# A change to a kernel

A Trainium2 kernel in raw Bass. Each change is traced through the code before it is run; then its result is given, and at the end why.

## The inputs

From the reference program:

~~~python
D_MODEL = 1024
BATCH = 1
SEQ = 256
DEPTH = 1
N_MIXERS = 2
N_ATTN_LAYERS = (DEPTH + N_MIXERS - 1) // N_MIXERS
N_FOURIER_LAYERS = DEPTH // N_MIXERS
N_DIFF_HEADS = 8
DIFF_HEAD_DIM = D_MODEL // N_DIFF_HEADS // 2
DIFF_V_DIM = 2 * DIFF_HEAD_DIM
Q_BLOCK = 128
N_FOURIER_GROUPS = 4
FOURIER_GROUP_DIM = D_MODEL // N_FOURIER_GROUPS
N_EXPERT_GROUPS = 4
EXPERTS_PER_GROUP = 4
N_EXPERTS = N_EXPERT_GROUPS * EXPERTS_PER_GROUP
EXPERT_TOP_K = 2
D_EXPERT = D_MODEL // 2
N_ADA = 6
ADA_INIT_SCALE = 0.5
EPS = 1e-6
N_ATTN_HEADS = 8
ATTN_HEAD_DIM = 64
KV_LATENT = 256
N_IDX_HEADS = 8
IDX_HEAD_DIM = 32
TOPK_MAX = 256
N_RWKV_HEADS = 8
RWKV_HEAD_DIM = 64
DECAY_LORA = 64
AAA_LORA = 64
GATE_LORA = 160
N_GROUPS = 4
EXPERTS_PER_GROUP_2 = 8
N_EXPERTS_2 = N_GROUPS * EXPERTS_PER_GROUP_2
D_EXPERT_2 = 512
TOP_K_EXPERTS = 2
NORM_EPS = 1e-6
GN_EPS = 64e-5
ATTN_W = N_ATTN_HEADS * ATTN_HEAD_DIM
RWKV_W = N_RWKV_HEADS * RWKV_HEAD_DIM
IDX_Q_W = N_IDX_HEADS * IDX_HEAD_DIM
def setup_inputs(seed=0):
    out = dict(first_inputs(seed))
    for name, value in second_inputs(seed + 1).items():
        if name != "x":
            out[name + "_2"] = value
    return out
def setup_inputs(seed=0):
    import zlib
    import numpy as np
    out = dict(_drawn_inputs(seed))
    spreads = {}
    factors = {'norm_mix': 6.666,
     'norm_ffn': 4.158,
     'attn_lam_q1': 3.155,
     'attn_lam_k1': 102.712,
     'attn_lam_q2': 6.639,
     'attn_lam_k2': 8.0,
     'attn_subln': 4.716,
     'router_group_b': 8.0,
     'router_expert_b': 7.964,
     'mix_norm_g_2': 4.313,
     'kv_norm_g_2': 28.621,
     'q_norm_g_2': 30.375,
     'k_norm_g_2': 32.938,
     'rwkv_w2_2': 5.41,
     'rwkv_a0_2': 7.459,
     'rwkv_k_k_2': 200.0,
     'rwkv_k_a_2': 8.0,
     'rwkv_ln_w_2': 200.0,
     'rwkv_ln_b_2': 197.439,
     'moe_norm_g_2': 14.388,
     'router_expert_bias_2': 32.474,
     'rwkv_w0_2': 2.686}
    for name, (base, spread) in spreads.items():
        noise = np.random.default_rng([zlib.crc32(name.encode()), seed]).standard_normal(out[name].shape)
        drawn = base * np.exp(spread * noise) if base else spread * noise
        out[name] = __import__('jax').numpy.asarray(drawn.astype(out[name].dtype))
    for name, factor in factors.items():
        out[name] = (out[name] * factor).astype(out[name].dtype)
    return out
~~~

## The kernel

This version passes the check below. Parts that the changes do not touch are left out, as marked.

~~~python
import math
from contextlib import ExitStack
import numpy as np
import concourse.bass as bass
from concourse import mybir
F32 = mybir.dt.float32
I32 = mybir.dt.int32
ALU = mybir.AluOpType
ACT = mybir.ActivationFunctionType
X = mybir.AxisListType.X
P = 128
S = 256
D = 1024
NT = S // P
KC = D // P
EPS = 1e-6
CELL = 4096
SLOTS = 64
ROUNDS = S // SLOTS
# ... lines 20 to 32 left out
def build(nc, inp, out, debug=None, until=99):
    ctx = ExitStack()
    with ctx:
# ... lines 36 to 38 left out
        def sem(name):
            if name not in sems:
                sems[name] = nc.alloc_semaphore(name)
            return sems[name]
# ... lines 43 to 59 left out
        v_step = chain(nc.vector, "v_chain")
# ... lines 61 to 64 left out
        tmp = sb("tmp", CELL)
# ... lines 66 to 69 left out
        ident = sb("ident", P)
        ones = sb("ones", P)
        before = sb("before", P)
# ... lines 73 to 89 left out
        ps = [ctx.enter_context(nc.psum_tensor(f"ps{i}", [P, 512], F32)) for i in range(8)]
        x3 = x_sb[:, :].rearrange("p (t d) -> p t d", t=NT)
# ... lines 92 to 112 left out
        def load_perm(sp):
            vectors = (inp["norm_ffn"][0], inp["ada_b"][0, 3 * D:4 * D], inp["ada_b"][0, 4 * D:5 * D],
                       inp["moe_norm_g_2"][0], inp["ada_b_2"][0, 3 * D:4 * D], inp["ada_b_2"][0, 4 * D:5 * D])
            for i, src in enumerate(vectors):
                sp.dma_start(colsP[:, i * KC:(i + 1) * KC], src.rearrange("(p c) -> p c", c=KC)).then_inc(
# ... lines 118 to 191 left out
        def load_gate_bias(sp, dst):
            for i, m in enumerate((2, 5)):
                sp.dma_start(dst[:, i * D:(i + 1) * D], inp["ada_b_2"][0:1, m * D:(m + 1) * D]).then_inc(sem("g2_bias"), 16)
        def gate_row2(pe, i, bank):
            n = i % 2 * 512
            pe.wait_ge(sem("g2_summed"), 1)
            pe.matmul(bank[:, :], ones[:, :], g_b[:, i // 2, n:n + 512], start=True, stop=True).then_inc(sem("g2_psum"), 1)
        def gate_out2(act, i, bank):
            act.wait_ge(sem("g2_psum"), i + 1)
            act.activation(g_b[:, i // 2, i % 2 * 512:(i % 2 + 1) * 512], bank[:, :], ACT.Copy).then_inc(sem("g2_out"), 1)
# ... lines 202 to 212 left out
        def ada_columns(pe, vecs, bank, name, chunks=None, perm=False):
# ... lines 214 to 221 left out
        def vec_ready(eng, m):
            i = 4 * m + 3
            eng.wait_ge(sem(f"ada_used{ada_turn(i)}"), ada_earlier(i) + 1)
# ... lines 225 to 276 left out
        def hT_vector(v, n):
            for c in HT_VECTOR:
                v.wait_ge(sem("hT_psum"), 4 * n + c // 2 + 1)
                dst, src, scale, shift = hT_args(n, c)
                v.tensor_scalar(dst, src, scale, shift, ALU.mult, ALU.add).then_inc(sem("hT_done_v"), 1)
        def hT_scalar(act, n):
            act.wait_ge(sem("modc_ready"), (1, 2, 3, 4)[n])
            for c in HT_SCALAR:
                act.wait_ge(sem("hT_psum"), 4 * n + c // 2 + 1)
                dst, src, scale, shift = hT_args(n, c)
                act.activation(dst, src, ACT.Identity, scale=scale, bias=shift).then_inc(sem("hT_done_a"), 1)
# ... lines 288 to 338 left out
        def start_sync(sp):
# ... lines 340 to 343 left out
            sp.dma_start(x3, inp["x"][0].rearrange("(t p) d -> p t d", p=P)).then_inc(sem("x_loaded"), 16)
# ... lines 345 to 351 left out
            for name, n in ROWS_B:
                src = inp[name]
                src = src.rearrange("a h d -> (a h d)") if name == "rwkv_r_k_2" else src.rearrange("a n -> (a n)")
                sp.dma_start(rowsB[stB[name]:stB[name] + n, :], src.rearrange("(r n) -> r n", n=P)).then_inc(
# ... lines 356 to 366 left out
            for i, name in enumerate(("attn_lam_q1", "attn_lam_k1", "attn_lam_q2", "attn_lam_k2")):
                sp.dma_start(lam_in[:, i, :], inp[name][0:1, :].broadcast_to((P, 64))).then_inc(
                    sem("lam_loaded"), 16)
            load_perm(sp)
        def start_pool(pool):
            p_step(pool.memset(ident[:, :], 0.0))
            pool.affine_select(out=ident[:, :], in_=ident[:, :], compare_op=ALU.not_equal, fill=1.0, base=0,
                               pattern=[[-1, P]], channel_multiplier=1).then_inc(sem("ident"), 1)
# ... lines 375 to 385 left out
        def start_tensor(pe):
            pe.wait_ge(sem("ident"), 1)
            pe.wait_ge(sem("c_loaded"), 32)
            pe.transpose(ps[2][:, 0:16], rowsC, ident[0:16, 0:16]).then_inc(sem("c_psum"), 1)
# ... lines 390 to 396 left out
            pe.transpose(ps[0][:, 0:P], rowsA, ident[:, :]).then_inc(sem("colsA_psum"), 1)
# ... lines 398 to 429 left out
        def fill_modc(v, count, vec_scale, vec_shift, ps_shift, ps_scale, norm_col, ada_shift, ada_scale):
# ... lines 431 to 435 left out
            v.scalar_tensor_tensor(scale, scale, 1.0, norm_col, ALU.add, ALU.mult).then_inc(sem("modc_ready"), 1)
            v.wait_ge(sem("modc_ready"), count)
# ... lines 438 to 452 left out
        def gate_add(v, i, bank0):
            v.wait_ge(sem("gb_loaded"), 32)
            v.wait_ge(sem("g_psum"), i + 1)
            for n in range(2):
                a = g_b[:, i, n * 512:(n + 1) * 512]
                ins = v.tensor_tensor(a, ps[bank0 + n][:, :], a, ALU.add)
            ins.then_inc(sem("g_out"), 1)
        if True:
            def attention_sync(sp):
# ... lines 462 to 468 left out
                for i, m in enumerate((2, 5)):
                    sp.dma_start(g_b[:, i, :], inp["ada_b"][0:1, m * D:(m + 1) * D].broadcast_to((P, D))).then_inc(
# ... lines 471 to 483 left out
            def attention_tensor(pe):
# ... lines 485 to 535 left out
                def rows_b():
                    pe.wait_ge(sem("rowsB_loaded"), 16 * N_ROWS_B)
                    pe.transpose(ps[5][:, 0:P], rowsB, ident[:, :]).then_inc(sem("colsB_psum"), 1)
# ... lines 539 to 695 left out
        NG = 4
        def clear_router(pool, k, ne):
            pool.memset(router_w(ne), 0.0).then_inc(sem("router_clear"), 1)
        def load_router(sp, k, wg, we, bg, be):
# ... lines 700 to 702 left out
            sp.dma_start(rw[:, :, 0:NG], wg.rearrange("(p c) g -> p c g", p=P)).then_inc(sem(f"router{k}"), 16)
            sp.dma_start(rw[:, :, NG:NG + ne], we.rearrange("(p c) g -> p c g", p=P)).then_inc(sem(f"router{k}"), 16)
            if bg is not None:
                sp.dma_start(tmp[:, 2560:2560 + NG], bg.broadcast_to((P, NG))).then_inc(sem(f"router{k}"), 16)
            sp.dma_start(tmp[:, 2560 + NG:2560 + NG + ne], be.broadcast_to((P, ne))).then_inc(sem(f"router{k}"), 16)
# ... lines 708 to 728 left out
        def output_tensor(pe):
            pe.wait_ge(sem("g_out"), 1)
# ... lines 731 to 759 left out
            pe.wait_ge(sem("modc_ready"), 2)
# ... lines 761 to 789 left out
        QSLOTS = 32
        QROUNDS = S // QSLOTS
        Q_TAB = QROUNDS * NE_MAX + 4
        QUAD_TABLES = [acc[:, i * NT * Q_TAB:(i + 1) * NT * Q_TAB].rearrange("p (t n) -> p t n", t=NT) for i in range(3)]
# ... lines 794 to 797 left out
        def load_group(sp, quad, g, experts=(0, 4)):
# ... lines 799 to 813 left out
        def quad_slots(v, out_, tab, col):
            pos = QUAD_TABLES[0]
            for e in range(4):
                es = slice(e * QSLOTS, (e + 1) * QSLOTS)
                for t in range(NT):
                    p1, m1 = [a[:, t, col + e:col + e + 1] if isinstance(col, int) else a[:, t, bass.ds(col + e, 1)]
                              for a in (pos, tab)]
                    last = v.tensor_scalar(out_[:, t, es], slot_ids[:, 0:QSLOTS], p1, m1, ALU.is_equal, ALU.mult)
            return last
        quad_oh = tmp[:, 1024:1280].rearrange("p (t n) -> p t n", t=NT)
        def pair_slots(v, flat_out, pos, tab):
            out_ = flat_out.rearrange("p (t n) -> p t n", t=NT)
            for e in range(2):
                for t in range(NT):
                    last = v.tensor_scalar(out_[:, t, e * SLOTS:(e + 1) * SLOTS], slot_ids[:, :], pos[:, t, e:e + 1],
                                           tab[:, t, e:e + 1], ALU.is_equal, ALU.mult)
            return last
        def route(k, ne, has_bg):
            EP = ne // NG
            NR = NG + ne
            W_TAB = ROUNDS * ne + 2
            bias = tmp[:, 2560:2560 + NR]
            pos = pos_t[:, 0:NT * W_TAB].rearrange("p (t n) -> p t n", t=NT)
            mask = mask_t[:, 0:NT * W_TAB].rearrange("p (t n) -> p t n", t=NT)
            gate = gate_t[:, 0:NT * W_TAB].rearrange("p (t n) -> p t n", t=NT)
# ... lines 839 to 851 left out
            ohg, gs = t2(NT, NG), t2(NT, NG)
            prod = t2(NT, NG, EP)
            esel, e2, oh1, oh2, ew, em_ = [t2(NT, EP) for _ in range(6)]
            cnt, thr, rf = t2(ne), t2(4), t2(4)
            def per(a, n):
                return a.unsqueeze(2).broadcast_to((P, NT, n))
            if True:
                def route_pool(pool):
                    pool.iota(prio, pattern=[[-1, 8]], base=8, channel_multiplier=0,
                              allow_small_or_imprecise_dtypes=True).then_inc(sem("prio"), 1)
                    pool.memset(acc[:, 0:2 * D], 0.0).then_inc(sem("ada2_cleared"), 1)
                def route_tensor(pe):
# ... lines 864 to 870 stand in the diff
                def route_scalar(act):
                    act.wait_ge(sem("g_shifted"), k + 1)
                    act.activation(gs, gs, ACT.Exp).then_inc(sem("g_exp"), 1)
                    act.wait_ge(sem("d12"), k + 1)
                    act.activation(d12, d12, ACT.Exp).then_inc(sem("d12_exp"), 1)
                def route_vector(v):
                    v_step(v.memset(pos, 0.0))
                    v_step(v.memset(mask, 0.0))
                    v_step(v.memset(gate, 0.0))
                    v.wait_ge(sem("prio"), k + 1)
                    v.wait_ge(sem("logits"), k + 1)
                    for t in range(NT):
                        if has_bg:
                            v_step(v.tensor_tensor(L[:, t, :], ps[t][:, 0:NR], bias, ALU.add))
                        else:
                            v.tensor_copy(L[:, t, 0:NG], ps[t][:, 0:NG])
                            v_step(v.tensor_tensor(L[:, t, NG:], ps[t][:, NG:NR], bias[:, NG:], ALU.add))
                    G = L[:, :, 0:NG]
                    E4 = L[:, :, NG:].rearrange("p t (g e) -> p t g e", g=NG)
                    def first_max(src, n, top, best, oh):
                        v_step(v.tensor_reduce(top, src, X, ALU.max))
                        v_step(v.tensor_tensor(oh, src, per(top, n), ALU.is_equal))
                        v_step(v.tensor_tensor(oh, oh, prio[:, 0:n].unsqueeze(1).broadcast_to((P, NT, n)), ALU.mult))
                        v_step(v.tensor_reduce(best, oh, X, ALU.max))
                        v_step(v.tensor_tensor(oh, oh, per(best, n), ALU.is_equal))
                    first_max(G, NG, gm, em, ohg)
                    v.tensor_tensor(gs, G, per(gm, NG), ALU.subtract).then_inc(sem("g_shifted"), 1)
                    v_step(v.tensor_tensor(prod, E4, ohg.unsqueeze(3).broadcast_to((P, NT, NG, EP)), ALU.mult))
                    v_step(v.tensor_reduce(esel, prod.rearrange("p t g e -> p t e g"), X, ALU.add))
# ... lines 900 to 906 stand in the diff
                    v.wait_ge(sem("d12_exp"), k + 1)
                    v_step(v.tensor_scalar(w1, d12, 1.0, None, ALU.add))
# ... lines 909 to 938 stand in the diff
                    v_step(v.tensor_tensor(rf[:, 0:1], rf[:, 0:1], thr[:, 3:4], ALU.add))
                    v.tensor_scalar(rounds_i[:, :], rf[:, 0:1], 1.0, None, ALU.add).then_inc(sem(f"rounds{k}"), 1)
                    pair_slots(v, tmp[:, 1280:1536], pos, gate).then_inc(sem(f"oh_done{k}"), 1)
            return route_pool, route_tensor, route_scalar, route_vector
        def experts_quads(afterwards):
            NQ = NE_MAX // 4
            pos, mask, gate = QUAD_TABLES
            xg = hT_sb[:, 0:1024].rearrange("p (c n) -> p c n", c=KC)
            outb = hT_sb[:, 1024:2048]
            hid = tmp[:, 0:FE]
            hidT = tmp[:, FE:2 * FE].rearrange("p (f n) -> p f n", f=FC)
            oh = quad_oh
            ohw = tmp[:, 1280:1536].rearrange("p (t n) -> p t n", t=NT)
            pT = tmp[:, 1536:1792]
            y_ps, gate_ps, up_ps, out_ps = ps[0:4], ps[4], ps[5], ps[6:8]
            def count_rounds(eng):
                eng.wait_ge(sem("rounds"), 1)
                return eng.value_load(rounds_i[0:1, 0:1], min_val=1, max_val=QROUNDS)
            def quads_sync(sp):
# ... lines 958 to 960 left out
                sp.wait_ge(sem("rounds"), 1)
# ... lines 962 to 969 left out
                rounds = count_rounds(sp)
# ... lines 971 to 978 left out
            def quads_tensor(pe):
# ... lines 980 to 1000 left out
                def down(i, par):
# ... lines 1002 to 1009 left out
                    for f in range(FC):
# ... lines 1011 to 1015 left out
                        for h in range(2):
                            for e in range(4):
                                es = slice(e * QSLOTS, (e + 1) * QSLOTS)
                                right = w[e][:, f, h * 512:(h + 1) * 512] if f < 2 else w1[:, e, f % 2, h * 512:(h + 1) * 512]
                                last = pe.matmul(out_ps[h][es, :], hidT[:, f, es], right, start=(f == 0), stop=(f == FC - 1))
# ... lines 1021 to 1033 stand in the diff
                                         start=False, stop=stop, skip_group_check=True)
                        if stop:
                            last.then_inc(sem("q_y_done"), 1)
                def quad(i, par):
# ... lines 1038 to 1044 stand in the diff
                        pe.wait_ge(sem("q_out1_done"), it)
                        scatter(1, False)
                    pe.wait_ge(sem("q_oh_done"), it + 1)
                    for t in range(NT):
                        last = pe.transpose(out_ps[1][:, t * P:(t + 1) * P], ohw[:, t, :], ident[:, :])
# ... lines 1050 to 1052 left out
                    for f in range(FC):
                        last = pe.transpose(out_ps[0][:, f * P:(f + 1) * P], hid.rearrange("p (q f) -> p f q", f=FC)[:, f, :], ident[:, :])
                    last.then_inc(sem("q_hidT_psum"), 1)
                    pe.wait_ge(sem("q_oh_done"), it + 2)
                    gather(0)
                    gather(1)
# ... lines 1059 to 1064 stand in the diff
                quad(0, 0)
                quad(0, 1)
                rounds = count_rounds(pe)
                with pe.Fori(1, rounds * (NQ // 2)) as i:
                    quad(i, 0)
                    quad(i, 1)
                for h in range(2):
                    pe.wait_ge(sem(f"q_out{h}_done"), rounds * NQ)
                    scatter(h, True)
            def quads_scalar(act):
# ... lines 1075 to 1083 left out
                rounds = count_rounds(act)
# ... lines 1085 to 1089 left out
                for h in range(2):
                    act.wait_ge(sem("q_y_done"), 2 * h + 2)
                    act.activation(x3[:, 1, h * 512:(h + 1) * 512], y_ps[2 + h][:, :], ACT.Copy).then_inc(sem("x_last1"), 1)
            def quads_vector(v):
                v.wait_ge(sem("g2_out"), 4)
                rounds = count_rounds(v)
                with v.Fori(0, rounds * NQ) as it:
# ... lines 1097 to 1101 left out
                    quad_slots(v, ohw, gate, 4 * it + 4).then_inc(sem("q_oh_done"), 1)
# ... lines 1103 to 1112 left out
                for h in range(2):
                    v.wait_ge(sem("q_y_done"), 2 * h + 1)
                    v.tensor_copy(x3[:, 0, h * 512:(h + 1) * 512], y_ps[h][:, :]).then_inc(sem("x_last0"), 1)
            return quads_sync, quads_tensor, quads_scalar, quads_vector
        def route_quads():
            k, ne, has_bg = 1, NE_MAX, False
            EP = ne // NG
            NR = NG + ne
            bias = tmp[:, 2560:2560 + NR]
            pos, mask, gate = QUAD_TABLES
# ... lines 1123 to 1135 left out
            ohg, gs = t2(NT, NG), t2(NT, NG)
            prod = t2(NT, NG, EP)
            esel, e2, oh1, oh2, ew, em_ = [t2(NT, EP) for _ in range(6)]
            cnt, thr, rf, first_slot = t2(1), t2(QROUNDS), t2(1), t2(QROUNDS)
            def per(a, n):
                return a.unsqueeze(2).broadcast_to((P, NT, n))
            if True:
                def route_pool(pool):
                    pool.iota(prio, pattern=[[-1, 8]], base=8, channel_multiplier=0,
                              allow_small_or_imprecise_dtypes=True).then_inc(sem("prio"), 1)
                    pool.iota(first_slot, pattern=[[QSLOTS, QROUNDS]], base=0, channel_multiplier=0,
                              allow_small_or_imprecise_dtypes=True).then_inc(sem("prio"), 1)
                    pool.wait_ge(sem("branch_out"), 8)
                    pool.memset(pos, 0.0).then_inc(sem("prio"), 1)
                    pool.memset(mask, 0.0).then_inc(sem("prio"), 1)
                    pool.memset(gate, 0.0).then_inc(sem("prio"), 1)
                def route_tensor(pe):
# ... lines 1153 to 1159 stand in the diff
                def route_scalar(act):
                    act.wait_ge(sem("g_shifted"), k + 1)
                    act.activation(gs, gs, ACT.Exp).then_inc(sem("g_exp"), 1)
                    act.wait_ge(sem("d12"), k + 1)
                    act.activation(d12, d12, ACT.Exp).then_inc(sem("d12_exp"), 1)
                    for i in range(2, 4):
                        gate_out2(act, i, ps[i])
                def route_vector(v):
                    v.wait_ge(sem("prio"), k + 5)
                    v.wait_ge(sem("logits"), k + 1)
                    for t in range(NT):
                        v.tensor_copy(L[:, t, 0:NG], ps[t][:, 0:NG])
                        v_step(v.tensor_tensor(L[:, t, NG:], ps[t][:, NG:NR], bias[:, NG:], ALU.add))
                    G = L[:, :, 0:NG]
                    E4 = L[:, :, NG:].rearrange("p t (g e) -> p t g e", g=NG)
                    def first_max(src, n, top, best, oh):
                        v_step(v.tensor_reduce(top, src, X, ALU.max))
                        v_step(v.tensor_tensor(oh, src, per(top, n), ALU.is_equal))
                        v_step(v.tensor_tensor(oh, oh, prio[:, 0:n].unsqueeze(1).broadcast_to((P, NT, n)), ALU.mult))
                        v_step(v.tensor_reduce(best, oh, X, ALU.max))
                        v_step(v.tensor_tensor(oh, oh, per(best, n), ALU.is_equal))
                    first_max(G, NG, gm, em, ohg)
                    v.tensor_tensor(gs, G, per(gm, NG), ALU.subtract).then_inc(sem("g_shifted"), 1)
                    v_step(v.tensor_tensor(prod, E4, ohg.unsqueeze(3).broadcast_to((P, NT, NG, EP)), ALU.mult))
                    v_step(v.tensor_reduce(esel, prod.rearrange("p t g e -> p t e g"), X, ALU.add))
# ... lines 1185 to 1223 stand in the diff
                    quad_slots(v, tmp[:, 1280:1536].rearrange("p (t n) -> p t n", t=NT), gate, 0).then_inc(sem("q_oh_done"), 1)
            return route_pool, route_tensor, route_scalar, route_vector
        def experts(k, ne, sides, afterwards):
            NP = ne // 2
            W_TAB = ROUNDS * ne + 2
            pos = pos_t[:, 0:NT * W_TAB].rearrange("p (t n) -> p t n", t=NT)
            mask = mask_t[:, 0:NT * W_TAB].rearrange("p (t n) -> p t n", t=NT)
            gate = gate_t[:, 0:NT * W_TAB].rearrange("p (t n) -> p t n", t=NT)
            xg = hT_sb[:, 0:1024].rearrange("p (c n) -> p c n", c=KC)
            outb = hT_sb[:, 1024:2048]
            hid = tmp[:, 0:FE]
            hidT = tmp[:, FE:2 * FE].rearrange("p (f n) -> p f n", f=FC)
            oh = tmp[:, 1024:1280].rearrange("p (t n) -> p t n", t=NT)
            ohw = tmp[:, 1280:1536].rearrange("p (t n) -> p t n", t=NT)
            pT = tmp[:, 1536:1792]
            y_ps, gate_ps, up_ps, out_ps = ps[0:4], ps[4], ps[5], ps[6:8]
# ... lines 1240 to 1247 left out
            def dst(e, j, par):
# ... lines 1249 to 1259 left out
            def load_spared(sp, pair, it, par):
                if not isinstance(it, int):
                    sp.wait_ge(sem("gate_used" + n), it - 1)
                for e in SPARE:
                    load_weights(sp, e, 0, pair, par)
# ... lines 1265 to 1268 left out
                            sp.wait_ge(sem(("gate_used", "up_used", "down_used")[j] + n), it)
                            load_weights(sp, e, j, pair, par)
            def count_rounds(eng):
# ... lines 1272 to 1280 stand in the diff
                        load_spared(sp, it + 1, it + 1, 1 - par)
                        load_rest(sp, it, it, par)
                        sides(sp, it)
                load_rest(sp, NP - 1, NP - 1, 1)
                sides(sp, NP - 1)
                rounds = count_rounds(sp)
                with sp.If(rounds > 1):
                    with sp.Fori(1, rounds) as q:
                        with sp.Fori(0, NP // 2) as i:
                            for par in range(2):
                                load_spared(sp, 2 * i + par, q * NP + 2 * i + par, par)
                                load_rest(sp, 2 * i + par, q * NP + 2 * i + par, par)
                sp.nop()
                afterwards(sp, rounds * NP)
            def pairs_tensor(pe):
# ... lines 1296 to 1302 left out
                def project(j, bank, par, gathered=None):
                    for c in range(KC):
                        if gathered is not None and c % 4 == 0:
                            pe.wait_ge(sem("gat_done" + n), gathered + c // 4 + 1)
                        for e in range(2):
                            last = pe.matmul(bank[e * SLOTS:(e + 1) * SLOTS, :], xg[:, c, e * SLOTS:(e + 1) * SLOTS],
                                             dst(e, j, par)[:, c, :], start=(c == 0), stop=(c == KC - 1))
                    return last
                def down():
                    for h in range(2):
                        for f in range(FC):
                            for e in range(2):
                                last = pe.matmul(out_ps[h][e * SLOTS:(e + 1) * SLOTS, :],
                                                 hidT[:, f, e * SLOTS:(e + 1) * SLOTS],
                                                 dst(e, 2, 0)[:, f, h * 512:(h + 1) * 512],
                                                 start=(f == 0), stop=(f == FC - 1))
# ... lines 1319 to 1330 stand in the diff
                                         start=False, stop=stop, skip_group_check=True)
                        if stop:
                            last.then_inc(sem("y_done" + n), 1)
                def pair(i, par):
                    it = 2 * i + par
                    for e in range(2):
# ... lines 1337 to 1343 stand in the diff
                        pe.wait_ge(sem("out1_done" + n), it)
                        scatter(1, False)
                    pe.wait_ge(sem("oh_done" + n), it + 1)
                    for t in range(NT):
                        last = pe.transpose(out_ps[1][:, t * P:(t + 1) * P], ohw[:, t, :], ident[:, :])
# ... lines 1349 to 1353 left out
                    for f in range(FC):
                        last = pe.transpose(out_ps[0][:, f * P:(f + 1) * P], hid.rearrange("p (q f) -> p f q", f=FC)[:, f, :], ident[:, :])
# ... lines 1356 to 1358 left out
                    gather(1)
                    pe.wait_ge(sem("pT_done" + n), it + 1)
                    pe.wait_ge(sem("hidT_done" + n), it + 1)
# ... lines 1362 to 1367 stand in the diff
                pair(0, 0)
                pair(0, 1)
                rounds = count_rounds(pe)
                with pe.Fori(1, rounds * (NP // 2)) as i:
                    pair(i, 0)
                    pair(i, 1)
                for h in range(2):
                    pe.wait_ge(sem(f"out{h}_done" + n), rounds * NP)
                    scatter(h, True)
            def pairs_scalar(act):
# ... lines 1378 to 1386 left out
                rounds = count_rounds(act)
# ... lines 1388 to 1393 left out
                for h in range(2):
                    act.wait_ge(sem("y_done" + n), 2 * h + 2)
                    act.activation(x3[:, 1, h * 512:(h + 1) * 512], y_ps[2 + h][:, :], ACT.Copy).then_inc(sem("x_new" + n), 1)
            def pairs_vector(v):
# ... lines 1398 to 1426 left out
                rounds = count_rounds(v)
# ... lines 1428 to 1434 left out
                for h in range(2):
                    v.wait_ge(sem("y_done" + n), 2 * h + 1)
                    v.tensor_copy(x3[:, 0, h * 512:(h + 1) * 512], y_ps[h][:, :]).then_inc(sem("x_new" + n), 1)
# ... lines 1438 to 1448 left out
        def after_first(sp, last_pair):
            sp.dma_start(g_b[:, 0, :], inp["norm_final"].rearrange("(a n) -> a n", a=1).broadcast_to((P, D))).then_inc(
# ... lines 1451 to 1519 left out
        def p2_load(sp, i, dst, src):
            sp.dma_start(dst, src).then_inc(sem(f"p2_loaded{i % MIX_CELLS}"), 16)
# ... lines 1522 to 1581 left out
        def head_norm(v, sq, st, act_sem, who, a):
# ... lines 1583 to 1588 left out
            v.tensor_tensor(g, g, st6[:, st:st + 16].unsqueeze(2).broadcast_to((P, 16, 64)), ALU.mult).then_inc(sem("norm_vec"), 1)
# ... lines 1590 to 1604 left out
        if True:
# ... lines 1606 to 1694 left out
            def project_scalar(act):
# ... lines 1696 to 1702 left out
                act.activation(tmp[:, 1024:1536], ps[2][:, :], ACT.Copy).then_inc(sem("pj_out"), 1)
                act.wait_ge(sem("pj_out"), at("pj_q_out", 2))
                act.activation(acc[:, 4096:5120], tmp[:, 0:1024], ACT.Square).then_inc(sem("pj_out"), 1)
# ... lines 1706 to 1714 left out
                act.activation(tmp[:, 1536:2048], ps[3][:, :], ACT.Copy).then_inc(sem("pj_out"), 1)
# ... lines 1716 to 1726 left out
            def project_vector(v):
# ... lines 1728 to 1742 left out
                v.tensor_tensor(kvl, kvl, st6[:, 6:8].unsqueeze(2).broadcast_to((P, NT, S)), ALU.mult).then_inc(sem("norm_vec"), 1)
# ... lines 1744 to 2151 left out
        if True:
# ... lines 2153 to 2180 left out
            def recur_tensor(pe):
# ... lines 2182 to 2206 left out
                def steps(u):
# ... lines 2208 to 2245 left out
                    def turned():
                        pe.wait_ge(sem("i_gh"), 2 * u + 1)
                        pe.matmul(ps[B][js, 0:P], mat(b, UH)[:, 64:P], ident[:, :], start=True, stop=True).then_inc(sem("i_sol"), 1)
# ... lines 2249 to 2272 left out
            def recur_scalar(act):
                def steps(u):
                    h, t, js, q, b = inst(u)
                    B = 4 * b
                    def sq(n, dst):
                        def f():
                            act.wait_ge(sem(f"i_sq{b}"), 3 * (u // 2) + n)
                            k = 2 if n < 3 else 1
                            act.activation(mat(b, dst, k), ps[B + 2][:, 0:k * P], ACT.Copy).then_inc(sem(f"i_q{b}"), 1)
# ... lines 2282 to 2312 left out
            def recur_vector(v):
                def steps(u):
                    h, t, js, q, b = inst(u)
                    B = 4 * b
                    def first():
# ... lines 2318 to 2320 left out
                        v.tensor_tensor(mat(b, PTA), mat(b, QTA), ident[:, :], ALU.add).then_inc(sem(f"i_q{b}"), 1)
# ... lines 2322 to 2327 left out
                    def grown(n, src, dst):
                        def f():
                            v.wait_ge(sem(f"i_gr{b}"), 3 * (u // 2) + n)
                            v.tensor_tensor(mat(b, dst), ps[B + 1][:, 0:P], mat(b, src), ALU.add).then_inc(sem(f"i_pt{b}"), 1)
# ... lines 2332 to 2336 left out
                    def sol():
# ... lines 2338 to 2340 left out
                        v.tensor_tensor(exp_g[b].rearrange("p (c d) -> p c d", c=4),
                                        Gs[:, t, h, :].unsqueeze(1).broadcast_to((P, 4, 64)),
                                        chunk_of.unsqueeze(2).broadcast_to((P, 4, 64)), ALU.mult).then_inc(sem("i_gh"), 1)
                    def maps():
                        v.wait_ge(sem("i_maps"), u + 1)
                        v.tensor_tensor(MT[js, q, 4 * t:4 * t + 4, :], ps[B + 2][js, 0:S].rearrange("p (c d) -> p c d", c=4),
                                        ident[js, js].unsqueeze(1).broadcast_to((64, 4, 64)), ALU.add).then_inc(sem("i_mdone"), 1)
# ... lines 2348 to 2359 left out
        if True:
# ... lines 2361 to 2463 left out
            def scan_vector(v):
# ... lines 2465 to 2472 left out
                for c in range(NC - 1):
                    for par in range(2):
                        js = slice(par * 64, par * 64 + 64)
                        v.wait_ge(sem("state_psum"), 2 * c + par + 1)
                        v.tensor_tensor(SS[js, :, c + 1, :], state_bank(c, par)[js, 0:S].rearrange("p (q d) -> p q d", q=4),
                                        wC[js, :, c].unsqueeze(2).broadcast_to((64, 4, 64)), ALU.mult).then_inc(sem("state"), 1)
# ... lines 2479 to 2545 left out
        if True:
# ... lines 2547 to 2557 left out
            def merge_tensor(pe):
# ... lines 2559 to 2571 left out
                pe.wait_ge(sem("g2_out"), 2)
# ... lines 2573 to 2597 left out
            def merge_vector(v):
# ... lines 2599 to 2604 left out
                v.wait_ge(sem("g2_out"), 2)
# ... lines 2606 to 2610 left out
                v.scalar_tensor_tensor(scale, scale, 1.0, colP("moe_norm_g_2"), ALU.add, ALU.mult).then_inc(sem("modc_ready"), 1)
                rms_vector(v, 4, xn3, perm=True)
                hT_vector(v, 3)
        def store(sp):
            for t in range(NT):
                sp.wait_ge(sem(f"x_last{t}"), 2)
                sp.dma_start(out[0, t * P:(t + 1) * P, :], x3[:, t, :]).then_inc(sem("stored"), 16)
# ... lines 2618 to 2670 left out
def kernel(**inputs):
# ... lines 2672 to 2675 left out
    for name, value in inputs.items():
# ... lines 2677 to 2680 left out
        inp[name] = nc.dram_tensor("in_" + name, a.shape, mybir.dt.from_np(a.dtype), kind="ExternalInput").ap()
# ... lines 2682 to 2685 left out
~~~

## The check

Each version is built for the chip and then run in the instruction-level simulator with its race detector on. The run must end, and the outputs must be finite and agree with the reference within bounds. A version can fail by a data race, a semaphore race, a deadlock, NaN or inf, wrong values, a read of memory that it has not written, or a refusal by the build. The simulator fills memory that was never written with NaN and refuses most reads of bytes that still belong to an earlier tile.

## Change 1, to the kernel above

~~~diff
--- before.py
+++ after.py
@@ -864,7 +864,8 @@
                     pe.wait_ge(sem("masked"), k + 1)
                     pe.matmul(ps[1][:, 0:ne], before[:, :], mask[:, 0, 0:ne], start=True, stop=True)
                     pe.matmul(ps[1][:, ne:2 * ne], ones[:, :], mask[:, 0, 0:ne], start=True, stop=False)
-                    pe.matmul(ps[1][:, ne:2 * ne], before[:, :], mask[:, 1, 0:ne], start=False, stop=True)
+                    pe.matmul(ps[1][:, ne:2 * ne], before[:, :], mask[:, 1, 0:ne], start=False, stop=True).then_inc(
+                        sem("places"), 1)
                     pe.matmul(ps[1][:, 2 * ne:3 * ne], ones[:, :], mask[:, 0, 0:ne], start=True, stop=False)
                     pe.matmul(ps[1][:, 2 * ne:3 * ne], ones[:, :], mask[:, 1, 0:ne], start=False, stop=True).then_inc(
                         sem("places"), 1)
@@ -900,7 +901,19 @@
                     first_max(esel, EP, v1, m1, oh1)
                     v_step(v.scalar_tensor_tensor(e2, oh1, -BIG, esel, ALU.mult, ALU.add))
                     first_max(e2, EP, v2, m2, oh2)
+                    v_step(v.tensor_tensor(em_, oh1, oh2, ALU.add))
+                    def per_expert(tab, src):
+                        return v.tensor_tensor(tab[:, :, 0:ne].rearrange("p t (g e) -> p t g e", g=NG),
+                                               ohg.unsqueeze(3).broadcast_to((P, NT, NG, EP)),
+                                               src.unsqueeze(2).broadcast_to((P, NT, NG, EP)), ALU.mult)
+                    per_expert(mask, em_).then_inc(sem("masked"), 1)
                     v.tensor_tensor(d12, v2, v1, ALU.subtract).then_inc(sem("d12"), 1)
+                    gate_add(v, 1, 2)
+                    v.wait_ge(sem("places"), 2 * k + 1)
+                    pp = ps[1][:, 0:NT * ne].rearrange("p (t n) -> p t n", t=NT)
+                    v_step(v.tensor_scalar(pos[:, :, 0:ne], pp, 0.0, None, ALU.add))
+                    v.wait_ge(sem("masked"), k + 1)
+                    pair_slots(v, tmp[:, 1024:1280], pos, mask).then_inc(sem(f"oh_first{k}"), 1)
                     v.wait_ge(sem("g_exp"), k + 1)
                     v_step(v.tensor_reduce(zs, gs, X, ALU.add))
                     v_step(v.reciprocal(gw, zs))
@@ -909,30 +922,16 @@
                     v_step(v.reciprocal(w1, w1))
                     v_step(v.tensor_tensor(w1, w1, gw, ALU.mult))
                     v_step(v.tensor_tensor(w2, w1, d12, ALU.mult))
-                    v_step(v.tensor_tensor(em_, oh1, oh2, ALU.add))
                     v_step(v.tensor_tensor(oh1, oh1, per(w1, EP), ALU.mult))
                     v_step(v.tensor_tensor(oh2, oh2, per(w2, EP), ALU.mult))
                     v_step(v.tensor_tensor(ew, oh1, oh2, ALU.add))
-                    for dst, src in ((mask, em_), (gate, ew)):
-                        ins = v.tensor_tensor(dst[:, :, 0:ne].rearrange("p t (g e) -> p t g e", g=NG),
-                                              ohg.unsqueeze(3).broadcast_to((P, NT, NG, EP)),
-                                              src.unsqueeze(2).broadcast_to((P, NT, NG, EP)), ALU.mult)
-                        if dst is mask:
-                            ins.then_inc(sem("masked"), 1)
-                        else:
-                            v_step(ins)
-                    v.wait_ge(sem("masked"), k + 1)
+                    v_step(per_expert(gate, ew))
                     for q in range(1, ROUNDS):
+                        v.tensor_scalar(pos[:, :, q * ne:(q + 1) * ne], pp, -float(q * SLOTS), None, ALU.add)
                         v.tensor_copy(mask[:, :, q * ne:(q + 1) * ne], mask[:, :, 0:ne])
                         v.tensor_copy(gate[:, :, q * ne:(q + 1) * ne], gate[:, :, 0:ne])
-                    if k == 0:
-                        gate_add(v, 1, 2)
-                    v.wait_ge(sem("places"), k + 1)
-                    pp = ps[1][:, 0:NT * ne].rearrange("p (t n) -> p t n", t=NT)
-                    for q in range(ROUNDS):
-                        v.tensor_scalar(pos[:, :, q * ne:(q + 1) * ne], pp, -float(q * SLOTS), None, ALU.add)
+                    v.wait_ge(sem("places"), 2 * k + 2)
                     v_step(v.tensor_reduce(cnt[:, 0:1], ps[1][:, 2 * ne:3 * ne], X, ALU.max))
-                    pair_slots(v, tmp[:, 1024:1280], pos, mask).then_inc(sem(f"oh_first{k}"), 1)
                     for q in range(1, ROUNDS):
                         v_step(v.tensor_scalar(thr[:, q:q + 1], cnt[:, 0:1], float(q * SLOTS), None, ALU.is_gt))
                     v_step(v.tensor_tensor(rf[:, 0:1], thr[:, 1:2], thr[:, 2:3], ALU.add))
@@ -1021,13 +1020,10 @@
                             if f == 3 and h == 0:
                                 last.then_inc(sem("q_out0_psum"), 1)
                     last.then_inc(sem("q_used"), 1)
-                def own_rows():
-                    pe.wait_ge(sem("g2_out"), 4)
-                    pe.wait_ge(sem("rounds"), 1)
-                    for t in range(NT):
-                        for h in range(2):
-                            pe.matmul(y_ps[2 * t + h][:, :], ident[:, :], x3[:, t, h * 512:(h + 1) * 512],
-                                      start=True, stop=False, skip_group_check=True)
+                def own_rows(t):
+                    for h in range(2):
+                        pe.matmul(y_ps[2 * t + h][:, :], ident[:, :], x3[:, t, h * 512:(h + 1) * 512],
+                                  start=True, stop=False, skip_group_check=True)
                 def scatter(h, stop):
                     for t in range(NT):
                         last = pe.matmul(y_ps[2 * t + h][:, :], pT[:, t * P:(t + 1) * P], outb[:, h * 512:(h + 1) * 512],
@@ -1038,7 +1034,8 @@
                     it = 2 * i + par
                     project(i, 6 * par, gate_ps, 2 * it)
                     if isinstance(it, int) and it == 0:
-                        own_rows()
+                        pe.wait_ge(sem("rounds"), 1)
+                        own_rows(0)
                     else:
                         pe.wait_ge(sem("q_out0_done"), it)
                         scatter(0, False)
@@ -1059,6 +1056,8 @@
                     pe.wait_ge(sem("q_pT_done"), it + 1)
                     pe.wait_ge(sem("q_hidT_done"), it + 1)
                     down(i, par)
+                pe.wait_ge(sem("g2_out"), 4)
+                own_rows(1)
                 pe.wait_ge(sem("q_oh_first"), 1)
                 gather(0)
                 gather(1)
@@ -1153,7 +1152,8 @@
                     pe.wait_ge(sem("masked"), k + 1)
                     pe.matmul(ps[1][:, 0:ne], before[:, :], mask[:, 0, 0:ne], start=True, stop=True)
                     pe.matmul(ps[1][:, ne:2 * ne], ones[:, :], mask[:, 0, 0:ne], start=True, stop=False)
-                    pe.matmul(ps[1][:, ne:2 * ne], before[:, :], mask[:, 1, 0:ne], start=False, stop=True)
+                    pe.matmul(ps[1][:, ne:2 * ne], before[:, :], mask[:, 1, 0:ne], start=False, stop=True).then_inc(
+                        sem("places"), 1)
                     pe.matmul(ps[1][:, 2 * ne:3 * ne], ones[:, :], mask[:, 0, 0:ne], start=True, stop=False)
                     pe.matmul(ps[1][:, 2 * ne:3 * ne], ones[:, :], mask[:, 1, 0:ne], start=False, stop=True).then_inc(
                         sem("places"), 1)
@@ -1185,39 +1185,38 @@
                     first_max(esel, EP, v1, m1, oh1)
                     v_step(v.scalar_tensor_tensor(e2, oh1, -BIG, esel, ALU.mult, ALU.add))
                     first_max(e2, EP, v2, m2, oh2)
+                    v_step(v.tensor_tensor(em_, oh1, oh2, ALU.add))
+                    def per_expert(tab, src):
+                        return v.tensor_tensor(tab[:, :, 0:ne].rearrange("p t (g e) -> p t g e", g=NG),
+                                               ohg.unsqueeze(3).broadcast_to((P, NT, NG, EP)),
+                                               src.unsqueeze(2).broadcast_to((P, NT, NG, EP)), ALU.mult)
+                    per_expert(mask, em_).then_inc(sem("masked"), 1)
                     v.tensor_tensor(d12, v2, v1, ALU.subtract).then_inc(sem("d12"), 1)
                     v.wait_ge(sem("g_exp"), k + 1)
                     v_step(v.tensor_reduce(zs, gs, X, ALU.add))
                     v_step(v.reciprocal(gw, zs))
+                    v.wait_ge(sem("places"), 3)
+                    v_step(v.tensor_scalar(pos[:, :, 0:ne], ps[1][:, 0:NT * ne].rearrange("p (t n) -> p t n", t=NT), 0.0, None, ALU.add))
+                    v.wait_ge(sem("masked"), k + 1)
+                    quad_slots(v, quad_oh, mask, 0).then_inc(sem("q_oh_first"), 1)
                     v.wait_ge(sem("d12_exp"), k + 1)
                     v_step(v.tensor_scalar(w1, d12, 1.0, None, ALU.add))
                     v_step(v.reciprocal(w1, w1))
                     v_step(v.tensor_tensor(w1, w1, gw, ALU.mult))
                     v_step(v.tensor_tensor(w2, w1, d12, ALU.mult))
-                    v_step(v.tensor_tensor(em_, oh1, oh2, ALU.add))
                     v_step(v.tensor_tensor(oh1, oh1, per(w1, EP), ALU.mult))
                     v_step(v.tensor_tensor(oh2, oh2, per(w2, EP), ALU.mult))
                     v_step(v.tensor_tensor(ew, oh1, oh2, ALU.add))
-                    for dst, src in ((mask, em_), (gate, ew)):
-                        ins = v.tensor_tensor(dst[:, :, 0:ne].rearrange("p t (g e) -> p t g e", g=NG),
-                                              ohg.unsqueeze(3).broadcast_to((P, NT, NG, EP)),
-                                              src.unsqueeze(2).broadcast_to((P, NT, NG, EP)), ALU.mult)
-                        if dst is mask:
-                            ins.then_inc(sem("masked"), 1)
-                        else:
-                            v_step(ins)
-                    v.wait_ge(sem("masked"), k + 1)
-                    for t in range(NT):
-                        for tab in (mask, gate):
-                            v.tensor_copy(tab[:, t, ne:QROUNDS * ne].rearrange("p (q e) -> p q e", q=QROUNDS - 1),
-                                          tab[:, t, 0:ne].unsqueeze(1).broadcast_to((P, QROUNDS - 1, ne)))
-                    v.wait_ge(sem("places"), k + 1)
+                    v_step(per_expert(gate, ew))
+                    v.wait_ge(sem("places"), 4)
+                    v_step(v.tensor_reduce(cnt, ps[1][:, 2 * ne:3 * ne], X, ALU.max))
                     for t in range(NT):
                         v.tensor_tensor(pos[:, t, 0:QROUNDS * ne].rearrange("p (q e) -> p q e", q=QROUNDS),
                                         ps[1][:, t * ne:(t + 1) * ne].unsqueeze(1).broadcast_to((P, QROUNDS, ne)),
                                         first_slot.unsqueeze(2).broadcast_to((P, QROUNDS, ne)), ALU.subtract)
-                    v_step(v.tensor_reduce(cnt, ps[1][:, 2 * ne:3 * ne], X, ALU.max))
-                    quad_slots(v, quad_oh, mask, 0).then_inc(sem("q_oh_first"), 1)
+                        for tab in (mask, gate):
+                            v.tensor_copy(tab[:, t, ne:QROUNDS * ne].rearrange("p (q e) -> p q e", q=QROUNDS - 1),
+                                          tab[:, t, 0:ne].unsqueeze(1).broadcast_to((P, QROUNDS - 1, ne)))
                     v_step(v.tensor_tensor(thr, first_slot, cnt.broadcast_to((P, QROUNDS)), ALU.is_lt))
                     v_step(v.tensor_reduce(rf, thr, X, ALU.add))
                     v.tensor_scalar(rounds_i[:, :], rf, 1.0, None, ALU.max).then_inc(sem("rounds"), 1)
@@ -1272,9 +1271,10 @@
                 eng.wait_ge(sem("rounds" + n), 1)
                 return eng.value_load(rounds_i[0:1, 0:1], min_val=1, max_val=ROUNDS)
             def pairs_sync(sp):
-                sp.wait_ge(sem("rounds" + n), 1)
+                vec_ready(sp, 5)
+                load_spared(sp, 1, 1, 1)
+                sp.wait_ge(sem("modc_ready"), 2)
                 sides(sp, 0)
-                load_spared(sp, 1, 1, 1)
                 with sp.Fori(1, NP // 2) as i:
                     for par in (1, 0):
                         it = 2 * i - par
@@ -1319,12 +1319,10 @@
                         if h == 0:
                             last.then_inc(sem("out0_psum" + n), 1)
                     last.then_inc(sem("down_used" + n), 1)
-                def own_rows():
-                    pe.wait_ge(sem("rounds" + n), 1)
-                    for t in range(NT):
-                        for h in range(2):
-                            pe.matmul(y_ps[2 * t + h][:, :], ident[:, :], x3[:, t, h * 512:(h + 1) * 512],
-                                      start=True, stop=False, skip_group_check=True)
+                def own_rows(t):
+                    for h in range(2):
+                        pe.matmul(y_ps[2 * t + h][:, :], ident[:, :], x3[:, t, h * 512:(h + 1) * 512],
+                                  start=True, stop=False, skip_group_check=True)
                 def scatter(h, stop):
                     for t in range(NT):
                         last = pe.matmul(y_ps[2 * t + h][:, :], pT[:, t * P:(t + 1) * P], outb[:, h * 512:(h + 1) * 512],
@@ -1337,7 +1335,8 @@
                         wait_loaded(pe, e, 0, i, par)
                     project(0, gate_ps, par, 2 * it).then_inc(sem("gate_used" + n), 1)
                     if isinstance(it, int) and it == 0:
-                        own_rows()
+                        pe.wait_ge(sem("rounds" + n), 1)
+                        own_rows(0)
                     else:
                         pe.wait_ge(sem("out0_done" + n), it)
                         scatter(0, False)
@@ -1362,6 +1361,8 @@
                     for e in range(2):
                         wait_loaded(pe, e, 2, i, par)
                     down()
+                pe.wait_ge(sem("g_out"), 2)
+                own_rows(1)
                 pe.wait_ge(sem("oh_first" + n), 1)
                 gather(0)
                 gather(1)
~~~

### Trace

1. The hunks in diff order.
   - `route_tensor` (first MoE): a `places` increment is added on the second group's closing matmul in `ps[1]`.
   - `route_vector`: `em_`, the `mask` product and `masked` move up. `gate_add(v, 1, 2)` follows `d12`. `pos` and `oh_first` come earlier, with waits of `2*k+1` and `2*k+2`.
   - `quads_tensor`: `own_rows` is split by t over `ps[0:4]`. t=1 runs before `gather` under `g2_out` 4, and t=0 under `rounds`.
   - `route_quads`: the same `places` increment and reordering, with waits of 3 and 4.
   - `pairs_sync`: the `rounds` wait is replaced by `vec_ready(sp, 5)` and `modc_ready` 2, and `load_spared` precedes `sides`.
   - `pairs_tensor`: `own_rows` is split, with t=1 under `g_out` 2.

2. Do the `places` counts agree? With k=0, two increments take the semaphore to 1 and 2, and the waits are `2*k+1`=1 and `2*k+2`=2. With k=1 it goes to 3 and 4, and the waits are the literals 3 and 4. Both increments sit on matmuls of one queue, which the Trainium skill's TensorE page says start and complete in program order. No other increment can meet a wait early, so the counts close.

3. What does `places` = 2k+1 cover? The incrementing matmul closes `ps[1][:, ne:2*ne]`. Columns 0:2·ne are final, 0:64 when ne=32. DVE reads exactly `ps[1][:, 0:NT * ne]`, also 0:64. The values are complete.

4. What does PE do meanwhile? Directly after that increment come `pe.matmul(ps[1][:, 2 * ne:3 * ne], ones..., start=True, stop=False)` and the accumulating `mask[:, 1]` matmul, into columns 64:96 of the same tensor. `ps[1]` is [P, 512] F32, one full 2 KiB bank, and all 128 partitions are written. Neither matmul waits on DVE.

5. Is DVE held until these two end? In `route_quads` it passes `v.wait_ge(sem("places"), 3)` and issues the `tensor_scalar` whose input is `ps[1][:, 0:NT * ne]`. The wait for 4 stands much later, before `tensor_reduce(cnt, ...)`. In `route`, the wait is for 1 and the read follows at once; the wait for 2 also stands after `per_expert(gate, ew)`. So the two trailing matmuls and the DVE read have no order between them. Bytes are disjoint, but the bank and all four quadrants are shared.

6. Can timing alone hide it? In the first route DVE runs `gate_add`, two 512-column adds, between `masked` and the wait, so it probably arrives late. In the second, DVE has only `d12`, the `g_exp` wait, one reduce and one reciprocal, while PE does three matmuls before the increment and two after. No line forces DVE to arrive after the fourth and fifth. The Trainium skill's PSUM page states that a TensorE write and a VectorE read of one bank and quadrant collide even at disjoint columns, with an error and mostly wrong data for the reader. Before the change, the single increment on the final matmul excluded this.

7. Does the third group's `start=True` harm the earlier results? It clears written-bits of the bank, not data, and columns 0:64 receive no further accumulation before `own_rows(0)` under `rounds`. Their values stand.

8. Is the earlier `mask` visible? `per_expert(mask, em_)` follows `v_step` on `em_` and increments `masked`. PE waits `k + 1`, and DVE waits `masked` before the slot functions. `pos` is written through `v_step` first. The oh1 and oh2 scaling now follows the use of both in `em_`, which is complete. This ordering holds.

9. Are `pos`, `mask` and `gate` for later rounds filled? First route: q=1..3 write `pos[:, :, q*ne:(q+1)*ne]` with -64, -128, -192, while q=0 was written with 0.0. Quads: all 8 rounds are rewritten, round 0 with first_slot 0, which gives the same values. `mask` and `gate` copies follow `masked` and the `v_step` of `gate`. The rewrite of `pos` follows the slot reads on the same DVE queue, with `v_step` waits between them; later `v_step` calls separate it from the gate slots.

10. Could `oh_first` being early overwrite live scratch in `tmp[:, 1024:1280]`? The `t2` storage is in lines left out. `cnt`, `thr` and `rf` come from the same allocator and were already used after that write before the change. Nothing printed shows an overlap.

11. `own_rows(1)` in `pairs_tensor` writes `ps[2]` and `ps[3]`. `gate_add(v, 1, 2)` reads them and then raises `g_out`; `pe.wait_ge(sem("g_out"), 2)` orders that. In quads, `gate_out2` for i=2,3 reads `ps[2]` and `ps[3]` and takes `g2_out` to 4, which PE awaits. `own_rows(0)` writes `ps[0]` and `ps[1]` after `rounds`, which follows the logits and `cnt` reads. Later scatters use `start=False`, so the seed survives. These banks close.

12. Does moving `gate_add` deadlock? It waits `g_psum` 2. Before the change DVE reached it after `g_shifted`, `masked` and `d12`, and before any `places` wait. All three still come first, so PE gets every increment it had at that point.

13. `pairs_sync` loses its first `rounds` wait. `vec_ready(sp, 5)` waits on the use of cell index 23, the last of 24 when m runs 0 to 5. The regions of `dst` and `sides` are left out, so a conflict cannot be shown. `count_rounds(sp)` still waits `rounds` before its value load.

14. The counts, the seeds and the tables hold as far as printed. The strongest fault is step 5: at `places` 2k+1, PE still has two writes to `ps[1]` while DVE may read that bank, in both routes. A detector that judges PSUM by bank should report this; one that judges only bytes would let it through. A bank conflict is the likelier outcome, with a real share left for a pass.

Verdict before the run: it fails with a data race (chance of passing: 42 in 100).

### Result

The version failed with a data race.

~~~text
PsumBankConflict: PSUM bank conflict (core 0): DVE READ(ps1) and the earlier PE WRITE(ps1) both use PSUM bank 1, partitions 0-31, and nothing orders them: the earlier instruction is PE instruction #506 and engine DVE is only synchronized with PE instructions through #504.
Prior Instruction I-1074 :  PE Matmult out=[dt.float32@ps1_set+32:[[512, 128], [1, 16]]] in=[dt.float32@mask_t_set+66:[[260, 128], [1, 16]], dt.float32@ones_set:[[128, 128], [1, 128]]] start_tensor_calc=False stop_tensor_calc=True tile_size=(128, 128) tile_position=(0, 0)  update:S[places]++1
Current Instruction I-2290 : DVE TensorScalarPtr wait:S[places]>=1 out=[dt.float32@pos_t_set:[[260, 128], [66, 2], [1, 16]]] in=[dt.float32@ps1_set:[[512, 128], [1, 32]], 0] op0=AluOpType.add reverse0=False op1=AluOpType.bypass reverse1=False apply_transpose=False is_tensor_scalar_addr=False is_scalar_tensor_tensor=False is_tensor_tensor_scan=False negate_second_output=False  update:S[v_chain]++1
~~~

## Trying a fix

Step 5 found it. PE #506 is the fifth matmul of `route_tensor`, into `ps1_set+32`, columns 2·ne:3·ne with ne=16; `places` ≥ 1 covers only #504, the third. `route_quads` has the same slip at its wait for 3. Each DVE wait must cover the group's last matmul, which also protects the later `pp` reads.

~~~diff
--- before.py
+++ after.py
@@ -910,5 +910,5 @@
                     v.tensor_tensor(d12, v2, v1, ALU.subtract).then_inc(sem("d12"), 1)
                     gate_add(v, 1, 2)
-                    v.wait_ge(sem("places"), 2 * k + 1)
+                    v.wait_ge(sem("places"), 2 * k + 2)
                     pp = ps[1][:, 0:NT * ne].rearrange("p (t n) -> p t n", t=NT)
                     v_step(v.tensor_scalar(pos[:, :, 0:ne], pp, 0.0, None, ALU.add))
@@ -1196,5 +1196,5 @@
                     v_step(v.tensor_reduce(zs, gs, X, ALU.add))
                     v_step(v.reciprocal(gw, zs))
-                    v.wait_ge(sem("places"), 3)
+                    v.wait_ge(sem("places"), 4)
                     v_step(v.tensor_scalar(pos[:, :, 0:ne], ps[1][:, 0:NT * ne].rearrange("p (t n) -> p t n", t=NT), 0.0, None, ALU.add))
                     v.wait_ge(sem("masked"), k + 1)
~~~

Waits of 2 and 4 are met only by the fifth matmul of each route, so every DVE read of `ps[1]` follows all PE writes there. PE needs nothing from DVE after `masked` to reach them, so no deadlock arises. The slots are still built before the `w1`, `w2` and `gate` arithmetic; the later waits become redundant. The stopped run may hide a fault in the split `own_rows` or in the earlier loads of `pairs_sync`, whose regions are left out. Chance of passing: 77 in 100.

The patched version passed the check.

The pass confirms that waits of 2 and 4 cure the fault; the patched version was not run on a chip. The second route's edit was not tested alone. The overlap of the slot work with the count matmuls is given up, and the increment on each third matmul releases no wait by itself, though the counts of 2 and 4 include it. "every DVE read of `ps[1]` follows all PE writes there" is too wide: the logits reads precede these matmuls, and `own_rows(0)` writes `ps[1]` later.

## Why change 1 failed

The deciding rule comes from the PSUM page of the Trainium skill: a TensorE write and a VectorE read of one bank and 32-partition quadrant must be ordered, even at disjoint columns. In the kernel before the change, `places` came only from the final matmul, so the read followed all five.

On a chip, simultaneous accesses would raise the collision error and mostly give the reader wrong data, by that page. Whether timing makes them overlap here is not run.

The trace in hindsight. Steps 4 and 5 decided it, and they hold. The columns 0:64 and 64:96 are for ne=32; the reported first route has ne=16, so 0:32 and 32:48.

Step 6 guessed that the first route "probably arrives late"; the detector judged by ordering and reported that very route. The open doubt of step 14, bank or bytes, is settled: the message names the bank.

Steps 10 and 13 rested on left-out lines, the `t2` storage and the `dst` and `sides` regions. The patched version leaves both parts as they were and passed, so the check found no fault there.

To carry over. When a semaphore increment is moved earlier within a run of matmuls, list the later matmuls that still write the reader's PSUM bank in a 32-partition quadrant that it reads, and check that each is ordered against the reader, even where its columns are finished.
